# A change to a kernel

A Trainium2 kernel in raw Bass. Each change is traced through the code before it is run; then its result is given, and at the end why.

## The inputs

From the reference program:

~~~python
D_MODEL = 1024
BATCH = 1
SEQ = 256
DEPTH = 2
N_HEADS = 8
HEAD_DIM = 128
N_KV_HEADS = 2
ROPE_FRACTION_DIV = 4
ROPE_THETA = 500000.0
IDX_HEADS = 8
IDX_DIM = 64
TOPK_MAX = 256
Q_BLOCK = 128
CONF_WIDTH = D_MODEL
CONF_KERNEL = 31
SC_WIDTH = D_MODEL
SC_KERNEL = 3
FFN_DIM = 2816
FFN_KERNEL = 3
N_BRANCH = 3
NORM_EPS = 1e-6
Q_COLS = N_HEADS * HEAD_DIM
KV_COLS = N_KV_HEADS * HEAD_DIM
IQ_COLS = IDX_HEADS * IDX_DIM
IK_COLS = IDX_DIM
IW_COLS = IDX_HEADS
A_COLS = 2 * CONF_WIDTH
C_COLS = 3 * SC_WIDTH
G_COLS = N_BRANCH * D_MODEL
_IN_SIZES = (Q_COLS, KV_COLS, KV_COLS, IQ_COLS, IK_COLS, IW_COLS, A_COLS, C_COLS, G_COLS)
N_IN = sum(_IN_SIZES)
IN_SPLITS = tuple(sum(_IN_SIZES[:i + 1]) for i in range(len(_IN_SIZES) - 1))
CTX_LEN = 256
GRID_W = 64
HEAD_DIM_2 = D_MODEL // 16
N_FOURIER_GROUPS = 4
N_NA_HEADS = 4
N_GLA_HEADS = 4
N_GQA_HEADS = 4
N_GQA_KV_HEADS = 2
GQA_GROUP = N_GQA_HEADS // N_GQA_KV_HEADS
GLA_DK = HEAD_DIM_2 // 2
GLA_DV = HEAD_DIM_2
def setup_inputs(seed=0):
    out = dict(first_inputs(seed))
    for name, value in second_inputs(seed + 1).items():
        if name != "x":
            out[name + "_2"] = value
    return out
def setup_inputs(seed=0):
    import zlib
    import numpy as np
    out = dict(_drawn_inputs(seed))
    spreads = {}
    factors = {'q_norm_g': 6.402,
     'k_norm_g': 6.369,
     'conf_conv_b': 4.947,
     'conf_ln_b': 8.0,
     'ffn_conv_b': 4.998,
     'ctx_2': 2.877,
     'b_mod_2': 3.529,
     'na_q_norm_2': 8.0,
     'na_k_norm_2': 8.0,
     'na_rpb_2': 64.0,
     'gla_w_gate_f_2': 4.95,
     'gla_b_gate_f_2': 8.0,
     'gla_w_gate_b_2': 5.601,
     'gla_b_gate_b_2': 8.0,
     'gla_norm_2': 6.219,
     'gqa_q_norm_2': 8.0,
     'gqa_k_norm_2': 8.0}
    for name, (base, spread) in spreads.items():
        noise = np.random.default_rng([zlib.crc32(name.encode()), seed]).standard_normal(out[name].shape)
        drawn = base * np.exp(spread * noise) if base else spread * noise
        out[name] = jnp.asarray(drawn.astype(out[name].dtype))
    for name, factor in factors.items():
        out[name] = (out[name] * factor).astype(out[name].dtype)
    return out
~~~

## The kernel

This version passes the check below. Parts that the changes do not touch are left out, as marked.

~~~python
from contextlib import ExitStack
import numpy as np
import concourse.bass as bass
from concourse import mybir
from concourse.alu_op_type import AluOpType as ALU
ACT = mybir.ActivationFunctionType
F32 = mybir.dt.float32
I32 = mybir.dt.int32
AX_X = mybir.AxisListType.X
P = 128
D = 1024
KT = D // P
S = 256
TT = S // P
DEPTH = 2
HEADS, KV_HEADS, HD = 8, 2, 128
IDX_HEADS, IDX_DIM, TOP_K = 8, 64, 64
CONV_K, SC_K, FFN_K = 31, 3, 3
FFN = 2816
FT = FFN // P
EPS = 1e-6
NMOD = 9
# ... lines 23 to 25 left out
NEG = -1.0e30
TAKEN = -3.0e38
BANKS = 8
PACK = 12
BANK = 512
SLOTS = 4
GROUPS = ((0, 12), (12, 22))
# ... lines 33 to 36 left out
HALF = S // 2
FIRST = 2
# ... lines 39 to 46 left out
Q0, K0, V0, IQ0, IK0, IW0, A0, C0, G0 = np.cumsum([0] + _w)[:-1].tolist()
# ... lines 48 to 56 left out
P2 = {}
# ... lines 58 to 60 left out
    P2[_n] = _at
    _at += _c
P2_COLS = _at
CONST = {}
# ... lines 65 to 69 left out
    CONST[_n] = (_at, _c)
    _at += _c
CONST_COLS = _at
def shape_constants():
# ... lines 74 to 76 left out
    row = np.arange(P)
# ... lines 78 to 113 left out
    c["level"] = np.concatenate([x * 1.0 for x in levels], axis=1)
# ... lines 115 to 121 stand in the diff
    c["dft_d"] = np.concatenate([two(np.cos(a)), two(np.sin(a))], axis=1) / np.sqrt(S * HD2)
    c["sel"] = (row[:, None] % 32 == np.arange(2 * PACK)[None, :]) * 1.0
# ... lines 124 to 126 left out
    return np.concatenate([c[n] for n in CONST], axis=1).astype(np.float32)
def exchange(half):
    return [i + half if i < half else i - half if i < 2 * half else i for i in range(32)]
PIECES = NMOD * KT // 2
PACKS = PIECES // PACK
# ... lines 132 to 137 stand in the diff
        self.last_job = {}
# ... lines 139 to 149 left out
    def step(self, kind, l, *a):
        self.steps.append((kind, l, *a))
    def job(self, *name, chunk=None, on=None):
        self.number[name] = len(self.number)
        if on is not None:
            self.place.append(self.place[self.number[on]])
        else:
            b = self.next_bank % self.ring
            while b in self.held:
                b = (b + 1) % self.ring
            self.place.append((b, self.uses[b]))
            self.uses[b] += 1
            self.next_bank = b + 1
        if chunk is not None:
            if chunk not in self.last_job:
                self.chunks.append(chunk)
            self.last_job[chunk] = self.number[name]
    def hold(self, *name):
        self.held.add(self.place[self.number[name]][0])
    def release(self, *name):
        self.held.discard(self.place[self.number[name]][0])
# ... lines 171 to 179 left out
COLUMN_STEPS = 2 * NMOD * KT
FRONTS = 3
def column_turn(p, n):
    for _ in range(n):
        if p.columns < COLUMN_STEPS:
            p.step("modv", 0, p.columns // 2, p.columns % 2)
# ... lines 186 to 191 stand in the diff
        p.packed += 1
        p.step("mod_t", pack * PACK // PIECES, pack % (PIECES // PACK))
# ... lines 194 to 196 left out
def mod_step(p):
# ... lines 198 to 204 stand in the diff
        p.step("mod", l, c, p.late, p.uses[BANKS - 1])
        p.chunks.append(("mod", l, c))
# ... lines 207 to 209 left out
def plan_first(p, l):
    def mod(n):
# ... lines 212 to 234 left out
    for n in range(6):
        if n < 5:
# ... lines 237 to 246 stand in the diff
    conv = [(i, n) for i in range(KT) for n in range(4)]
# ... lines 248 to 261 left out
    units = [(h, t) for h in range(HEADS) for t in range(TT)]
# ... lines 263 to 302 left out
    while conv:
# ... lines 304 to 318 stand in the diff
    for i in range(KT):
# ... lines 320 to 328 left out
    for i in range(FT + 1):
        if i < FT:
            p.step("up", l, i)
            p.job("up", l, i, 0, chunk=("up", l, i))
# ... lines 333 to 339 stand in the diff
    parts = [(g, j) for g in range(len(GROUPS)) for j in range(KT // 2)]
# ... lines 341 to 353 left out
def at_banks(u):
# ... lines 355 to 362 stand in the diff
        for _ in range(n):
            mod_step(p)
# ... lines 365 to 371 stand in the diff
        p.job("spread2", l, n)
        mod(fill[n])
# ... lines 374 to 382 left out
    def fast_ffn(w, n):
# ... lines 384 to 388 left out
        for e, part in enumerate(parts):
# ... lines 390 to 396 left out
            for q in FIRST_ORDER if e == 0 else range(PROD):
# ... lines 398 to 403 stand in the diff
    p.job("gate_in", l, chunk=("w2", l, "gk"))
# ... lines 405 to 425 left out
    def value(t):
        p.step("vp", l, t)
        p.job("vp", l, t, chunk=("w2", l, "v"))
# ... lines 429 to 431 left out
    def gate_r(i):
        p.step("rp", l, i)
        p.job("rp", l, i, chunk=("w2", l, "glar"))
# ... lines 435 to 451 left out
        for hd in range(4):
            p.job("g_lv", l, s, hd, lp)
    def gla_scores(s, one, two, three=None):
        p.step("g_x", l, s)
# ... lines 456 to 466 stand in the diff
        for pr in range(2):
            p.step("g_o", l, s, pr)
            p.job("g_o", l, s, pr)
# ... lines 470 to 476 stand in the diff
            p.job("g_n", l, s, pr)
    s_first = 0 if last else 1
# ... lines 479 to 491 left out
    if last:
# ... lines 493 to 498 left out
        value(1)
        gla_keys()
# ... lines 501 to 509 stand in the diff
# ... lines 510 to 524 left out
# ... lines 525 to 538 stand in the diff
        for b in range(2):
            p.job("at", l, n, b)
    def out_front(i):
# ... lines 542 to 568 stand in the diff
            p.job("at_o", l, n // 2 - 2)
    if last:
# ... lines 571 to 586 left out
def build(nc, a, out):
# ... lines 588 to 593 left out
    job = plan.number
    steps = plan.steps
    with ExitStack() as ctx:
        def sb(name, cols):
            return ctx.enter_context(nc.sbuf_tensor(name, [P, cols], F32))
        def sem(name):
            return ctx.enter_context(nc.semaphore(name))
        psum = ctx.enter_context(nc.psum_tensor("psum", [P, BANKS, BANK], F32))
        consts = sb("consts", CONST_COLS)
        par1 = sb("par1", DEPTH * P1_COLS)
        par2 = sb("par2", DEPTH * P2_COLS)
        ring = sb("ring", SLOTS * SLOT)
        xz = sb("xz", KT * 2 * S)
        hh = sb("hh", KT * 2 * S)
# ... lines 608 to 612 left out
        def const(name):
            at, n = CONST[name]
            return consts[:, at:at + n]
        ident, ones, ones64 = const("ident"), const("ones"), const("ones64")
# ... lines 617 to 625 left out
        mod = mods[:, :].rearrange("p (l f s) -> p l f s", l=DEPTH, s=2)
        gw = gate_w[:, :].rearrange("p (l d c) -> p l d c", l=DEPTH, d=2)
        first = 2 * P
        eps_c, spare_c, spare_v = small[:, 0:1], small[:, 6:7], small[:, 7:8]
        craw = small[:, 24:40].rearrange("p (k s) -> p k s", s=2)
        stat = small[:, 1:8]
        class Carve:
            def __init__(self, base=0):
                self.at = base
            def __call__(self, *dims):
                n = int(np.prod(dims))
                v = arena[:, self.at:self.at + n]
                self.at += n
                assert self.at <= ARENA, self.at
                if len(dims) == 2:
                    v = v.rearrange("p (a b) -> p a b", a=dims[0])
                if len(dims) == 3:
                    v = v.rearrange("p (a b c) -> p a b c", a=dims[0], b=dims[1])
                if len(dims) == 4:
                    v = v.rearrange("p (a b c d) -> p a b c d", a=dims[0], b=dims[1], c=dims[2])
                return v
# ... lines 647 to 650 left out
        sq1 = wide[:, 24 * S:32 * S].rearrange("p (k t) -> p k t", k=KT)
# ... lines 652 to 661 left out
        rs = c(S)
        sd = c(S)
        after_norm = c.at
        qk_t = c(HEADS + KV_HEADS, S)
        merged = qk_t
        v_tok = c(TT, KV_HEADS * HD)
        iq_t = c(5, S)
        iw_s = c(TT, IDX_HEADS)
        aval = c(KT, S)
        aconv = c(KT, S)
# ... lines 672 to 749 left out
# ... lines 750 to 758 stand in the diff
        mixt = h
# ... lines 760 to 765 stand in the diff
        product_done = sem("product_done")
        bank_free = [sem(f"bank{b}_free") for b in range(BANKS)]
        loaded = [sem(f"slot{s}_loaded") for s in range(SLOTS)]
        x_in, x_in2, ones_in = sem("x_in"), sem("x_in2"), sem("ones_in")
        par_in, inputs_in, gate_w_in = sem("par_in"), sem("inputs_in"), sem("gate_w_in")
        norm_inverse = sem("norm_inverse")
        context_in = sem("context_in")
        bias_in = sem("bias_in")
# ... lines 774 to 776 left out
        rows_in = [sem("rows0_in"), sem("rows1_in")]
        c_rows_in, c_rows_ready, row_summed, late_consts_in = (sem("c_rows_in"), sem("c_rows_ready"), sem("row_summed"),
                                                               sem("late_consts_in"))
        scalar_step, vector_step = sem("scalar_step"), sem("vector_step")
        x_squared, h_ready = sem("x_squared"), sem("h_ready")
        qk_normed, qk_roped, idx_roped, idx_summed = sem("qk_normed"), sem("qk_roped"), sem("idx_roped"), sem("idx_summed")
        conv_done, centered, c_squared, ln_scaled, conf_ready = (sem("conv_done"), sem("centered"), sem("c_squared"),
                                                                 sem("ln_scaled"), sem("conf_ready"))
# ... lines 785 to 790 stand in the diff
        n_normed, n_roped = sem("n_normed"), sem("n_roped")
        gate_abs, gate_log, decay_log = sem("gate_abs"), sem("gate_log"), sem("decay_log")
        exponents, decays, decayed = sem("exponents"), sem("decays"), sem("decayed")
        gla_ready = sem("gla_ready")
        bias_ready = sem("bias_ready")
        wsum_ready, hsum_ready, asum_ready = sem("wsum_ready"), sem("hsum_ready"), sem("asum_ready")
        gate_silu, up7_done, residual_added = sem("gate_silu"), sem("up7_done"), sem("residual_added")
# ... lines 798 to 803 left out
        def bank(j):
            return psum[:, bank_of(j), :]
        def freed(j):
            return plan.place[j][1] + 1
        def produced(eng, j):
            eng.wait_ge(product_done, j + 1)
        def evacuated(eng, j):
            eng.wait_ge(bank_free[bank_of(j)], freed(j))
        def last_job(kind, l, *rest):
            return job[(kind, l, *rest)]
        def rows(w):
            return w.rearrange("(k p) n -> p k n", p=P)
        def pieces(name):
            kind, l = name[:2]
            cols = []
            if kind in ("qk", "v", "iq", "a", "c", "g"):
                w = rows(a["w_in"][l])
                i = name[2] if len(name) > 2 else 0
# ... lines 822 to 830 stand in the diff
                    cols = [(C0 + D + P * i, P), (C0 + 2 * D + P * i, P), (C0 + P * i, P)]
                elif kind == "g":
                    cols = [(G0 + 256 * i, 256)]
                src = [(w, c0, n) for c0, n in cols]
            elif kind in ("sc_out", "att_out", "conf_out", "wo", "out"):
                w = {"sc_out": "w_sc_out", "att_out": "w_attn_out", "conf_out": "w_conf_out", "wo": "w_o",
                     "out": "w_out_2"}[kind]
                src = [(rows(a[w][l]), 256 * name[2], 256)]
# ... lines 839 to 901 left out
        def sums_of(l, w):
            return FT // 2 * (l if w == FIRST else DEPTH)
        half_names = list(plan.halves)
# ... lines 905 to 914 stand in the diff
# ... lines 915 to 931 left out
        def gla_buffers(s, pr):
            cols = slice(s * S, (s + 1) * S)
# ... lines 934 to 939 left out
        def toeplitz(eng, l):
            rpb = a["na_rpb_2"]
            for hd in range(4):
# ... lines 943 to 949 stand in the diff
# ... lines 950 to 993 left out
        def _(pool):
# ... lines 995 to 998 left out
            pool.dma_start(consts[:, first:late_at], a["consts"][:, first:late_at]).then_inc(inputs_in, 16)
            pool.dma_start(par2[:, :].rearrange("p (l c) -> p l c", l=DEPTH),
                           a["par2"].rearrange("l p c -> p l c")).then_inc(inputs_in, 16)
            for q in range(4):
                pool.dma_start(gw[32 * q:32 * q + 32], a["gate_w"].rearrange("l d r c -> r l d c")).then_inc(gate_w_in, 16)
            c_src = a["c_rows"]
            pool.wait_ge(product_done, job[("aval", 0, 0)] + 1)
# ... lines 1006 to 1011 stand in the diff
                if kind == "modv" and r[1] == 1 and r[0] + 2 < NMOD * KT:
                    pool.wait_ge(row_summed, 2 * r[0] + 2)
                    load_row_tile(r[0] + 2)
                if kind == "mod_b":
                    pool.wait_ge(row_summed, COLUMN_STEPS)
                    pool.dma_start(consts[:, late_at:], a["consts"][:, late_at:]).then_inc(late_consts_in, 16)
# ... lines 1018 to 1020 left out
                elif kind == "norm2" and tokens(l, r[0]) > S:
                    n = r[0]
                    for k in range(KT):
# ... lines 1024 to 1029 stand in the diff
                    toeplitz(pool, l)
        @block.scalar
        def _(act):
            n_step = [0]
            def do(ins, s=None, v=None):
                if s is None:
                    n_step[0] += 1
                    s, v = scalar_step, n_step[0]
                ins.then_inc(s, 1)
                act.wait_ge(s, v)
            def free(ins, j):
                do(ins, bank_free[bank_of(j)], freed(j))
# ... lines 1042 to 1048 left out
            for kind, l, *r in steps:
# ... lines 1050 to 1081 left out
                elif kind == "qss":
# ... lines 1083 to 1087 left out
                    free(nc.scalar.activation(sdb[:, i % 2, :], bank(j)[:, 0:S], ACT.Sqrt, scale=1.0 / HD, bias=eps_c), j)
# ... lines 1089 to 1095 stand in the diff
                    if i >= 2:
# ... lines 1097 to 1141 left out
                    free(nc.scalar.activation(gates[:, r[0], :], bank(j)[:, 0:S], ACT.Sigmoid), j)
# ... lines 1143 to 1159 stand in the diff
                           conf_ready, KT * l + k + 1)
# ... lines 1161 to 1185 left out
                elif kind == "norm2":
                    n = r[0]
                    T = tokens(l, n)
# ... lines 1189 to 1265 left out
                elif kind == "np":
                    n, i = r
                    j = job[("np", l, n)]
                    T = n_tokens(l, i)
# ... lines 1270 to 1274 left out
                elif kind == "nss":
                    n, i = r
                    j = job[("nss", l, n)]
                    T = n_tokens(l, i)
# ... lines 1279 to 1396 left out
        def _(dve):
            n_step = [0]
            def do(ins, s=None, v=None):
                if s is None:
                    n_step[0] += 1
                    s, v = vector_step, n_step[0]
                ins.then_inc(s, 1)
                dve.wait_ge(s, v)
            def free(ins, j):
                do(ins, bank_free[bank_of(j)], freed(j))
# ... lines 1407 to 1424 left out
            for kind, l, *r in steps:
# ... lines 1426 to 1450 left out
                elif kind == "qrot":
                    m = r[0]
                    pair, turned = qk_t[0:32, 2 * m:2 * m + 2, :], qn[0:32]
                    cos, sin = (const(c)[0:32].rearrange("p (a t) -> p a t", a=1).to_broadcast([32, 2, S])
                                for c in ("cos_q", "sin_q"))
                    do(nc.vector.stream_shuffle(turned, pair, exchange(HD // 8)))
# ... lines 1457 to 1466 stand in the diff
                    do(nc.vector.stream_shuffle(tmp, iraw[:, i % 2, :], exchange(IDX_DIM // 8)))
                    do(tt(dst, iraw[:, i % 2, :], const("cos_i"), ALU.mult))
                    do(tt(tmp, tmp, const("sin_i"), ALU.mult))
                    do(tt(dst, dst, tmp, ALU.add), idx_roped, 5 * l + i + 1)
                elif kind == "idx":
                    t, hd = r
# ... lines 1473 to 1478 stand in the diff
                        ins = stt(score[:, t, 0:nk], rel[:, hd % 2, 0:nk], w, score[:, t, 0:nk], ALU.mult, ALU.add)
# ... lines 1480 to 1595 left out
                elif kind == "modv":
# ... lines 1597 to 1599 left out
                    if s == 0:
# ... lines 1601 to 1606 stand in the diff
                    do(tt(mod[:, l], mod[:, l], b.to_broadcast([P, NMOD * KT, 2]), ALU.add))
# ... lines 1608 to 1633 left out
                elif kind == "spread2":
                    n = r[0]
                    T = tokens(l, n)
# ... lines 1637 to 1766 left out
                elif kind == "out":
                    i = r[0]
                    T = x_only(l)
# ... lines 1770 to 1785 left out
                elif kind == "nss":
                    n, i = r
                    j = job[("nss", l, n)]
                    T = n_tokens(l, i)
# ... lines 1790 to 1861 left out
                elif kind == "g_d":
                    s, pr = r
# ... lines 1864 to 1867 left out
                elif kind == "g_w":
# ... lines 1869 to 1884 stand in the diff
# ... lines 1885 to 1906 left out
        def _(pe):
            mm = nc.tensor.matmul
            def begin(j):
                if freed(j) > 1:
                    pe.wait_ge(bank_free[bank_of(j)], freed(j) - 1)
                return bank(j)
            def arrived(name):
                pe.wait_ge(loaded[slot_of[name]], ready_at[name])
                return weights(name)
            def done(ins):
                ins.then_inc(product_done, 1)
            def project(j, w, c0, src, T, rows_=P, ready=None):
                o = begin(j)
                kt = w.shape[1]
                for k in range(kt):
                    if ready:
                        pe.wait_ge(ready[0], ready[1] + ready[2] * (k + 1))
                    ins = mm(o[0:rows_, 0:T], w[:, k, c0:c0 + rows_], src[:, k, 0:T], start=(k == 0), stop=(k == kt - 1))
                done(ins)
            def project_tok(j, w, c0, n, t):
                o = begin(j)
# ... lines 1928 to 1933 stand in the diff
# ... lines 1934 to 1938 left out
            for kind, l, *r in steps:
# ... lines 1940 to 1950 left out
                elif kind == "qk":
                    i = r[0]
                    project(job[("qk", l, i)], arrived(("qk", l, i // 2)), P * (i % 2), h, S,
                            ready=(h_ready, 2 * l * KT, 1) if i == 0 else None)
                elif kind == "qss":
                    i, j = r[0], job[("qss", l, r[0])]
# ... lines 1957 to 1968 stand in the diff
                    p0 = 64 * (hd % 2)
# ... lines 1970 to 1994 left out
                elif kind == "att_o":
# ... lines 1996 to 1999 left out
# ... lines 2000 to 2017 stand in the diff
# ... lines 2018 to 2021 left out
                    src = {"sc_out": scv, "att_out": attn, "conf_out": aconv, "wo": merged}[kind]
                    project(job[(kind, l, i)], arrived((kind, l, i // 2)), P * (i % 2), src, S,
                            ready=tiles.get(kind) if i == 0 else None)
# ... lines 2025 to 2060 left out
                elif kind == "norm2":
                    n = r[0]
                    T = tokens(l, n)
# ... lines 2064 to 2185 left out
                elif kind == "nss":
                    n, i = r
                    T = n_tokens(l, i)
# ... lines 2189 to 2296 left out
                elif kind == "at_s":
# ... lines 2298 to 2301 left out
                    c0, nk = (0, 2 * S) if s == 0 else (S, S)
# ... lines 2303 to 2309 stand in the diff
                        else:
                            p0, qi, ki = 64 * (hd // 2), 4 + hd % 2, 6
                        ins = mm(o[b][:, 0:nk], nq[p0:p0 + 64, qi, s * S + t * P:s * S + (t + 1) * P],
                                 nq[p0:p0 + 64, ki, c0:c0 + nk], start=True, stop=not biased)
                        if not biased:
# ... lines 2315 to 2321 stand in the diff
                    u = mix_units(l == DEPTH - 1)[n]
# ... lines 2323 to 2337 left out
                elif kind == "at_o":
# ... lines 2339 to 2344 left out
                    for n, kt in enumerate(tiles):
                        for b, hd in enumerate(hds):
                            p0 = 64 * (hd % 2)
                            vc = hd * HD2 if kk == "na" else 256 + (hd // 2) * HD2
# ... lines 2349 to 2363 stand in the diff
                        o, order = bank(job[("out", l, i)]), rest
# ... lines 2365 to 2375 stand in the diff
                    done(ins)
INPUTS = ["w_in", "w_attn_out", "w_conf_out", "w_sc_out", "w_o", "w_up", "w_down", "ffn1_w1_2", "ffn1_w3_2",
# ... lines 2378 to 2382 left out
def lay_out(inputs):
    i = {k: np.asarray(v) for k, v in inputs.items()}
    arrays = {n: np.ascontiguousarray(i[n]) for n in INPUTS}
# ... lines 2386 to 2391 stand in the diff
    arrays["par1"] = np.ascontiguousarray(np.concatenate(
# ... lines 2393 to 2408 left out
    arrays = lay_out(inputs)
# ... lines 2410 to 2414 left out
~~~

## The check

Each version is built for the chip and then run in the instruction-level simulator with its race detector on. The run must end, and the outputs must be finite and agree with the reference within bounds. A version can fail by a data race, a semaphore race, a deadlock, NaN or inf, wrong values, a read of memory that it has not written, or a refusal by the build. The simulator fills memory that was never written with NaN and refuses most reads of bytes that still belong to an earlier tile.

## Change 1, to the kernel above

~~~diff
--- before.py
+++ after.py
@@ -115,7 +115,8 @@
     t = np.arange(S)
     start = np.clip(t % 64 - 8, 0, 64 - 16)
     seen = (t[None, :] % 64 >= start[:, None]) & (t[None, :] % 64 < start[:, None] + 16)
-    c["window"] = np.where(seen, 0.0, NEG).reshape(TT, P, S).transpose(1, 0, 2).reshape(P, TT * S)
+    mirrored = np.where(seen, 0.0, NEG).reshape(TT, 2, 64, S)[:, :, ::-1].reshape(TT, P, S)
+    c["window"] = mirrored.transpose(1, 0, 2).reshape(P, TT * S)
     d = np.arange(HD2)
     a = 2 * np.pi * np.outer(d, d) / HD2
     two = lambda m: np.kron(np.eye(2), m)
@@ -132,6 +133,7 @@
 class Plan:
     def __init__(self):
         self.columns = 0
+        self.rows = 0
         self.steps = []
         self.number = {}
         self.chunks = []
@@ -186,6 +188,12 @@
             p.columns += 1
             if p.columns == COLUMN_STEPS:
                 p.step("mod_b", 0)
+def row_turn(p, turn):
+    if p.rows < 2 * PACK:
+        p.step("modw", DEPTH - 1, p.rows, turn)
+        p.rows += 1
+        if p.rows == 2 * PACK and turn:
+            p.step("mod_w", DEPTH - 1, turn)
 def mod_turn(p):
     if p.packed < p.pieces // PACK:
         pack = p.packed
@@ -198,7 +206,7 @@
     n = p.pieces
     if not p.late:
         mod_turn(p)
-    if n < DEPTH * PIECES:
+    if n < PIECES + PACK:
         l, c = n // PIECES, n % PIECES
         p.pieces += 1
         p.ring = BANKS - 1
@@ -237,10 +245,6 @@
             i = INDEX_ORDER[n]
             p.step("iq", l, n, i)
             p.job("iq", l, n, chunk=("iq", l, i // 2))
-        if n == 5:
-            for t in range(TT):
-                p.step("iw", l, t)
-                p.job("iw", l, t, chunk=("iq", l, 2))
         if n >= 1:
             p.step("irot", l, n - 1, INDEX_ORDER[n - 1])
     scores = [(t, h) for t in range(TT) for h in range(IDX_HEADS)]
@@ -304,15 +308,23 @@
         p.step("conv", l, *conv.pop(0))
     if l == 0:
         p.step("mod_c", l)
-    p.step("mean", l)
-    p.job("mean", l)
     for i in range(KT):
+        if i == 1:
+            p.step("mean_parts", l)
+            p.job("mean_parts", l)
+        elif i == 2:
+            p.step("mean", l)
+            p.job("mean", l)
         p.step("sc_out", l, i)
         p.job("sc_out", l, i, chunk=("sc_out", l, i // 2))
         column_turn(p, 1)
-    p.step("var", l)
-    p.job("var", l)
     for i in range(KT):
+        if i == 0:
+            p.step("var_parts", l)
+            p.job("var_parts", l)
+        elif i == 1:
+            p.step("var", l)
+            p.job("var", l)
         p.step("att_out", l, i)
         p.job("att_out", l, i, chunk=("att_out", l, i // 2))
         column_turn(p, 1)
@@ -333,7 +345,7 @@
             p.job("up", l, i, 1, chunk=("up", l, i))
         if i >= 1:
             p.step("up_act", l, i - 1)
-            if i < FT - 1:
+            if i < FT - 2:
                 column_turn(p, 2)
         if i == FT - 2:
             p.step("wsum", l, FIRST, "downh", 0, 0)
@@ -355,8 +367,8 @@
     return 2 if u[1] == 0 else 1
 def turn_pieces(last):
     if last:
-        return [1, 1, 1, 1, 1, 1, 1, 0, 0, 0, 0, 0]
-    return [1, 1, 1, 1, 0, 1, 0, 1, 1, 1, 0, 1, 0, 1, 0, 0, 0, 0, 0, 0]
+        return [0] * 12
+    return [0] * 20
 def plan_second(p, l):
     last = l == DEPTH - 1
     def mod(n):
@@ -365,7 +377,7 @@
     def norm(n):
         p.step("norm2", l, n)
         p.job("ss2", l, n)
-        fill = (1, 2, 0) if l else (1, 3, 1)
+        fill = (0, 0, 0) if l else (1, 3, 0)
         if fill[n]:
             mod(1)
         p.step("spread2", l, n)
@@ -398,6 +410,11 @@
                 p.job(*name, q, chunk=name)
             if e == 2:
                 mod_turn(p)
+            if e == 0:
+                p.rows = 0
+                p.step("mod_r", l, 2 * l + w)
+            else:
+                row_turn(p, 2 * l + w)
     fast_ffn(0, 0)
     norm(1)
     p.step("gate_in", l)
@@ -456,11 +473,17 @@
         for hd in range(4):
             p.job("g_x", l, s, hd)
         gla_level(s, 0)
+        if s == 0 and not last:
+            gla_norm(1)
+            p.step("g_d", l, 1, 0)
+            p.step("g_d", l, 1, 1)
         one()
         gla_level(s, 1)
         if three:
             two()
         gla_level(s, 2)
+        if s == 0:
+            flips()
         (three or two)()
         gla_level(s, 3)
     def gla_out(s):
@@ -470,7 +493,6 @@
     def flips():
         for hd in range(4):
             p.step("na_bias", l, hd)
-            p.job("flip", l, hd)
     def gla_norm(s):
         for pr in range(2):
             p.step("g_n", l, s, pr)
@@ -501,9 +523,7 @@
         fourier_cols(0)
         p.step("na_load", l)
         gla_state()
-        gla_scores(0, lambda: value(2), lambda: value(3), lambda: gate_r(0))
-        gate_r(1)
-        flips()
+        gla_scores(0, lambda: value(2), lambda: gate_r(0), lambda: gate_r(1))
     else:
         value(0)
         for part in (1, 2):
@@ -525,14 +545,7 @@
         fourier_cols(1)
         for part in (1, 2):
             p.step("g_mul", l, 0, part)
-        gla_scores(0, lambda: value(3), lambda: gate_r(0))
-        gla_norm(1)
-        p.step("g_d", l, 1, 0)
-        gate_r(1)
-        flips()
-        p.step("g_d", l, 1, 1)
-        p.step("g_w", l, 1, 0)
-        p.step("g_w", l, 1, 1)
+        gla_scores(0, lambda: gate_r(0), lambda: gate_r(1))
     units = mix_units(last)
     def scores(n):
         p.step("at_s", l, n)
@@ -542,27 +555,42 @@
         p.step("out_front", l, i)
         p.job("out_front", l, i, chunk=("out", l, i // 2))
         p.hold("out_front", l, i)
+    scores(0)
+    for b in range(2):
+        p.hold("at", l, 0, b)
     gla_out(0)
-    scores(0)
-    gla_norm(0)
+    p.step("at", l, 0)
     scores(1)
-    scale_at = {5: (0, 0), 7: (0, 1)} if last else {13: (0, 0), 15: (0, 1)}
+    for b in range(2):
+        p.hold("at", l, 1, b)
+    p.step("at", l, 1)
+    value(3)
+    for n in range(2):
+        for b in range(2):
+            p.release("at", l, n, b)
     for n in range(len(units) + 4):
         if n < len(units):
             if n >= 2:
                 scores(n)
-            p.step("at", l, n)
-        if n in scale_at:
-            p.step("g_d", l, *scale_at[n])
-            p.step("g_w", l, *scale_at[n])
+                p.step("at", l, n)
+        if n == len(units) - 1:
+            gla_norm(0)
         if 1 <= n <= len(units):
             p.step("at_n", l, n - 1)
-        if len(units) - 1 <= n < len(units) + 2:
+        if n in (2, 3) and not last:
+            p.step("g_w", l, 1, n - 2)
+        if n == len(units):
+            for pr in range(2):
+                p.step("g_d", l, 0, pr)
+                p.step("g_w", l, 0, pr)
+        if len(units) - 1 <= n <= len(units):
             out_front(n - len(units) + 1)
         if 2 <= n < len(units) + 2:
             p.step("at_t", l, n - 2)
             for b in range(at_banks(units[n - 2])):
                 p.job("at_t", l, n - 2, b)
+        if n == len(units) + 1:
+            out_front(2)
         mod(turn_pieces(last)[n])
         if n >= 4 and n % 2 == 0:
             p.step("at_o", l, n // 2 - 2)
@@ -750,9 +778,6 @@
         c = Carve(union)
         p2 = c(4, 2, 2 * S)
         pt2 = c(2, 2, 4, S)
-        c = Carve(after_norm)
-        nab = c(4, TT, S)
-        assert c.at <= after_norm + 4 * S * 2
         c = Carve(four_at)
         nab_raw = c(4, TT, S)
         stat2 = small[:, 8:24]
@@ -760,6 +785,7 @@
         late_at = CONST["level"][0]
         c_rows = consts[:, late_at:late_at + 2 * D].rearrange("p (s k) -> p s k", s=2)
         row_buf = mod_rows[:, 0:2 * D].rearrange("p (b k) -> p b k", b=2)
+        late_row = consts[:, CONST["cos_q"][0]:CONST["cos_q"][0] + D]
         row_product = arena[:, 40 * S:44 * S]
         spare = CONST["cos_q"][0]
         mixf = consts[:, spare:spare + 4 * S].rearrange("p (g t) -> p g t", g=2)
@@ -785,6 +811,8 @@
         max_ready, exp_done, p_normed = sem("max_ready"), sem("exp_done"), sem("p_normed")
         sc_ready, merged_ready = sem("sc_ready"), sem("merged_ready")
         up_seeded, up_silu, act_ready = sem("up_seeded"), sem("up_silu"), sem("act_ready")
+        late_row_in, late_row_ready = sem("late_row_in"), sem("late_row_ready")
+        late_rows_in, late_row_summed = [sem("late_rows0_in"), sem("late_rows1_in")], sem("late_row_summed")
         mod_taken, mod_moved = sem("mod_taken"), sem("mod_moved")
         x2_squared, x2_scaled, h2_ready = sem("x2_squared"), sem("x2_scaled"), sem("h2_ready")
         z_ready, residual_top = sem("z_ready"), sem("residual_top")
@@ -822,9 +850,9 @@
                 if kind == "qk":
                     cols = [(Q0 + 256 * i, 256)]
                 elif kind == "v":
-                    cols = [(V0, 256)]
+                    cols = [(V0, 256), (IW0, IDX_HEADS)]
                 elif kind == "iq":
-                    cols = [(IQ0 + 256 * i, 256)] if i < 2 else [(IK0, IDX_DIM), (IK0, IDX_DIM + IDX_HEADS)]
+                    cols = [(IQ0 + 256 * i, 256)] if i < 2 else [(IK0, IDX_DIM), (IK0, IDX_DIM)]
                 elif kind == "a":
                     cols = [(A0 + D + P * i, P), (A0 + P * i, P)]
                 elif kind == "c":
@@ -905,10 +933,10 @@
         def ffn_at(l, w):
             return 2 * l + w
         n_packs = -(-NMOD * KT // 2 // PACK)
-        mod_t_jobs = [None] + [job[("mod_t", DEPTH - 1, i)] for i in range(n_packs)]
+        mod_t_jobs = [None] + [job[("mod_t", DEPTH - 1, i)] for i in range(n_packs) if i == 0]
         part_at = {(st[1], st[2]): late_part if st[3] else mod_part for st in steps if st[0] == "mod_m"}
         def packs(l, i):
-            return i + 1
+            return [0].index(i) + 1
         def mod_count(l, i):
             return plan.last_mod[("mod", l, min(PACK * (i + 1), NMOD * KT // 2) - 1)]
         def unit_before(hd, t, d):
@@ -943,7 +971,8 @@
                 for row in range(4):
                     base = ((l * 4 + hd) * 15 + 7 - row) * 31 + 15 - 63
                     src = bass.AP(tensor=rpb.tensor, offset=base, ap=[[1, 64], [31, 4], [1, 64]])
-                    dst = nab_raw[64 * (row % 2):64 * (row % 2) + 64, hd, row // 2, :].rearrange("p (j c) -> p j c", j=4)
+                    p0 = 64 * ((row + hd) % 2)
+                    dst = nab_raw[p0:p0 + 64, hd, row // 2, :].rearrange("p (j c) -> p j c", j=4)
                     eng.dma_start(dst, src).then_inc(bias_in, 16)
         def squares(n):
             return sq_next if n and n % 2 == 0 else sq1
@@ -1006,6 +1035,8 @@
             pool.dma_start(c_rows, bass.AP(tensor=c_src.tensor, offset=0, ap=[[0, P], [D, 2], [1, D]])).then_inc(c_rows_in, 16)
             def load_row_tile(n):
                 pool.dma_start(row_buf[:, n % 2, :], a["w_mod_rows"][n * P:(n + 1) * P, :]).then_inc(rows_in[n % 2], 16)
+            def load_late_rows(w, n):
+                pool.dma_start(row_buf[:, n % 2, :], a["w_mod_late_rows"][(w // 2 * 2 * PACK + n) * P:(w // 2 * 2 * PACK + n + 1) * P, :]).then_inc(late_rows_in[n % 2], 16)
             load_row_tile(0)
             load_row_tile(1)
             for kind, l, *r in steps:
@@ -1024,6 +1055,22 @@
                         pool.wait_ge(x2_scaled, spread_count(l, n, k))
                         nc.gpsimd.tensor_scalar(h[:, k, S:2 * S], h[:, k, S:2 * S], mod[:, l, (3 * n + 1) * KT + k, 1:2],
                                                 mod[:, l, 3 * n * KT + k, 1:2], ALU.mult, ALU.add).then_inc(z_ready, 1)
+                elif kind == "mod_r":
+                    w = r[0]
+                    if w == 0:
+                        pool.wait_ge(row_summed, COLUMN_STEPS)
+                    else:
+                        pool.wait_ge(late_row_summed, 2 * PACK * w)
+                        if w == 1:
+                            produced(pool, job[("out", 0, KT - 1)])
+                    pool.dma_start(late_row, bass.AP(tensor=c_src.tensor, offset=w % 2 * D, ap=[[0, P], [1, D]])).then_inc(late_row_in, 16)
+                    load_late_rows(w, 0)
+                    load_late_rows(w, 1)
+                elif kind == "modw":
+                    n = r[0]
+                    if n + 2 < 2 * PACK:
+                        pool.wait_ge(late_row_summed, 2 * PACK * r[1] + n + 1)
+                        load_late_rows(r[1], n + 2)
                 elif kind == "na_load":
                     produced(pool, job[("four1", l, 0 if l == DEPTH - 1 else 1, TT - 1)])
                     pool.wait_ge(exponents, exp_count(l, 0, 0))
@@ -1089,7 +1136,9 @@
                 elif kind == "v":
                     j = job[("v", l, r[0])]
                     produced(act, j)
-                    free(nc.scalar.activation(v_tok[:, r[0], :], bank(j)[:, 0:256], ACT.Copy), j)
+                    do(nc.scalar.activation(v_tok[:, r[0], :], bank(j)[:, 0:256], ACT.Copy))
+                    free(nc.scalar.activation(iw_s[:, r[0], :], bank(j)[:, 256:256 + IDX_HEADS], ACT.Copy,
+                                              scale=IDX_HEADS ** -0.5 * IDX_DIM ** -0.5), j)
                 elif kind == "iq":
                     i, j = r[0], job[("iq", l, r[0])]
                     produced(act, j)
@@ -1143,17 +1192,24 @@
                 elif kind == "mod_c":
                     act.wait_ge(c_rows_in, 16)
                     do(nc.scalar.activation(c_rows, c_rows, ACT.Silu), c_rows_ready, 1)
+                elif kind == "mod_r":
+                    act.wait_ge(late_row_in, 16 * (r[0] + 1))
+                    do(nc.scalar.activation(late_row, late_row, ACT.Silu), late_row_ready, r[0] + 1)
+                elif kind in ("mean_parts", "var_parts"):
+                    j = job[(kind, l)]
+                    produced(act, j)
+                    free(nc.scalar.activation(sd[:, 0:S], bank(j)[:, 0:S], ACT.Copy), j)
                 elif kind == "mean":
                     j = job[("mean", l)]
                     produced(act, j)
-                    free(nc.scalar.activation(rs[:, 0:S], bank(j)[:, 0:S], ACT.Copy, scale=1.0 / D), j)
+                    free(nc.scalar.activation(rs[:, 0:S], bank(j)[:, 0:S], ACT.Copy, scale=1.0 / (32 * D)), j)
                     for k in range(KT):
                         act.wait_ge(centered, KT * l + k + 1)
                         do(nc.scalar.activation(sq1[:, k, :], aconv[:, k, :], ACT.Square), c_squared, KT * l + k + 1)
                 elif kind == "var":
                     j = job[("var", l)]
                     produced(act, j)
-                    free(nc.scalar.activation(sd[:, 0:S], bank(j)[:, 0:S], ACT.Sqrt, scale=1.0 / D, bias=eps_c), j)
+                    free(nc.scalar.activation(sd[:, 0:S], bank(j)[:, 0:S], ACT.Sqrt, scale=1.0 / (32 * D), bias=eps_c), j)
                     for k in range(KT):
                         act.wait_ge(ln_scaled, KT * l + k + 1)
                         do(nc.scalar.activation(aconv[:, k, :], aconv[:, k, :], ACT.Silu, bias=par("ln_b", l, k)),
@@ -1457,10 +1513,6 @@
                     do(tt(turned, turned, sin, ALU.mult))
                     do(tt(pair, pair, cos, ALU.mult))
                     do(tt(pair, pair, turned, ALU.add), qk_roped, (HEADS + KV_HEADS) // 2 * l + m + 1)
-                elif kind == "iw":
-                    j = job[("iw", l, r[0])]
-                    produced(dve, j)
-                    free(ts(iw_s[:, r[0], :], bank(j)[:, 0:IDX_HEADS], IDX_HEADS ** -0.5 * IDX_DIM ** -0.5, None, ALU.mult), j)
                 elif kind == "irot":
                     i, dst = r[0], iq_t[:, r[1], :]
                     evacuated(dve, job[("iq", l, i)])
@@ -1473,6 +1525,8 @@
                     j, n, nk = job[("idx", l, t, hd)], (l * TT + t) * IDX_HEADS + hd, P * (t + 1)
                     evacuated(dve, j)
                     w = iw_s[:, t, hd:hd + 1]
+                    if hd == 0:
+                        evacuated(dve, job[("v", l, t)])
                     if hd == 0:
                         ins = ts(score[:, t, 0:nk], rel[:, hd % 2, 0:nk], w, None, ALU.mult)
                     else:
@@ -1601,6 +1655,27 @@
                         dve.wait_ge(rows_in[n % 2], 16 * (n // 2 + 1))
                     do(stt(row_product, row_buf[:, n % 2, :], 1.0, c_rows[:, s, :], ALU.mult, ALU.mult,
                            accum_out=mod[:, l, n, s:s + 1]), row_summed, 2 * n + s + 1)
+                elif kind == "modw":
+                    n, w = r
+                    f, s = 2 * PACK * (1 + w // 2) + n, w % 2
+                    if n == 0:
+                        dve.wait_ge(late_row_ready, w + 1)
+                    dve.wait_ge(late_rows_in[n % 2], 16 * (PACK * w + n // 2 + 1))
+                    buf = row_buf[:, n % 2, :]
+                    do(stt(buf, buf, 1.0, late_row, ALU.mult, ALU.mult, accum_out=mod[:, l, f, s:s + 1]),
+                       late_row_summed, 2 * PACK * w + n + 1)
+                elif kind == "mod_w":
+                    n, i, cols = 2 * PACK, 1 + r[0] // 2, 2 if r[0] == 1 else 1
+                    f0 = n * i
+                    b0 = l * P2_COLS + P2["b_mod"] + f0
+                    m = mod[:, l, f0:f0 + n, 0:cols]
+                    b = par2[:, b0:b0 + n].rearrange("p (f s) -> p f s", s=1)
+                    do(tt(m, m, b.to_broadcast([P, n, cols]), ALU.add))
+                    m = mod[:, l, (3 * i + 1) * KT:(3 * i + 2) * KT, 0:cols]
+                    do(ts(m, m, 1.0, None, ALU.add))
+                    if i == 2:
+                        m = mod[:, l, (3 * i + 2) * KT:(3 * i + 3) * KT, 0:cols]
+                        do(ts(m, m, 0.5, None, ALU.mult))
                 elif kind == "mod_b":
                     b0 = l * P2_COLS + P2["b_mod"]
                     b = par2[:, b0:b0 + NMOD * KT].rearrange("p (f s) -> p f s", s=1)
@@ -1869,16 +1944,15 @@
                     s, pr = r
                     n = gla_index(l, s, pr)
                     evacuated(dve, job[("rp", l, pr)])
-                    produced(dve, job[("rp", l, 1)])
+                    produced(dve, job[("vp", l, 2 * TT - 1)])
                     _sq, raw_o, _sd = gla_buffers(s, pr)
                     do(tt(mixt[:, 4 + pr, s * S:(s + 1) * S], raw_o, r_t[:, pr, s * S:(s + 1) * S], ALU.mult),
                        gla_ready, n + 1)
                 elif kind == "na_bias":
                     at, _n = CONST["window"]
                     win = consts[:, at:at + TT * S].rearrange("p (t k) -> p t k", t=TT)
-                    j = job[("flip", l, r[0])]
-                    produced(dve, j)
-                    free(tt(nab[:, r[0]], bank(j).rearrange("p (t k) -> p t k", t=TT), win, ALU.add), j)
+                    dve.wait_ge(bias_in, 256 * (l + 1))
+                    do(tt(nab_raw[:, r[0]], nab_raw[:, r[0]], win, ALU.add), bias_ready, 4 * l + r[0] + 1)
                 elif kind == "at_s":
                     n = r[0]
                     m = at_index(l, n)
@@ -1928,6 +2002,14 @@
                 for k in range(KT):
                     ins = mm(o[:, 0:n], h[:, k, t * P:(t + 1) * P], w[:, k, c0:c0 + n], start=(k == 0), stop=(k == KT - 1))
                 done(ins)
+            def column_sums(j, src, ready, before):
+                o = begin(j)
+                for n in range(KT // 4):
+                    for g in range(4):
+                        pe.wait_ge(ready, before + 4 * n + g + 1)
+                        ins = mm(o[32 * g:32 * g + 32, 0:S], ones[:, 0:32], src[:, 4 * n + g, :],
+                                 start=(n == 0), stop=(n == KT // 4 - 1))
+                done(ins)
             def spread(j, n, T):
                 pe.wait_ge(norm_inverse, n + 1)
                 o, rows = begin(j), 32 * T // P
@@ -1957,12 +2039,10 @@
                     evacuated(pe, job[("qk", l, i)])
                     done(mm(begin(j)[:, 0:S], ones, sqb[:, i % 2, :], start=True, stop=True))
                 elif kind == "v":
-                    project_tok(job[("v", l, r[0])], arrived(("v", l)), 0, 256, r[0])
+                    project_tok(job[("v", l, r[0])], arrived(("v", l)), 0, 256 + IDX_HEADS, r[0])
                 elif kind == "iq":
                     n, i = r
                     project(job[("iq", l, n)], arrived(("iq", l, i // 2)), P * (i % 2), h, S)
-                elif kind == "iw":
-                    project_tok(job[("iw", l, r[0])], arrived(("iq", l, 2)), P, IDX_HEADS, r[0])
                 elif kind == "idx":
                     t, hd = r
                     nk = P * (t + 1)
@@ -2000,18 +2080,13 @@
                     o = begin(job[("att_o", l, hd)])
                     mm(o[:, 0:S], v_tok[:, 0, g * HD:(g + 1) * HD], pt[:, hd % 2, 0, :], start=True, stop=False)
                     done(mm(o[:, P:S], v_tok[:, 1, g * HD:(g + 1) * HD], pt[:, hd % 2, 1, P:S], start=False, stop=True))
-                elif kind == "mean":
-                    o = begin(job[("mean", l)])
-                    for k in range(KT):
-                        pe.wait_ge(conv_done, KT * l + k + 1)
-                        ins = mm(o[:, 0:S], ones, aconv[:, k, :], start=(k == 0), stop=(k == KT - 1))
-                    done(ins)
-                elif kind == "var":
-                    o = begin(job[("var", l)])
-                    for k in range(KT):
-                        pe.wait_ge(c_squared, KT * l + k + 1)
-                        ins = mm(o[:, 0:S], ones, sq1[:, k, :], start=(k == 0), stop=(k == KT - 1))
-                    done(ins)
+                elif kind == "mean_parts":
+                    column_sums(job[("mean_parts", l)], aconv, conv_done, KT * l)
+                elif kind == "var_parts":
+                    column_sums(job[("var_parts", l)], sq1, c_squared, KT * l)
+                elif kind in ("mean", "var"):
+                    evacuated(pe, job[(kind + "_parts", l)])
+                    done(mm(begin(job[(kind, l)])[:, 0:S], ones, sd[:, 0:S], start=True, stop=True))
                 elif kind in ("sc_out", "att_out", "conf_out", "wo"):
                     i = r[0]
                     if kind == "sc_out":
@@ -2303,7 +2378,7 @@
                     o = [begin(job[("at", l, n, b)]) for b in range(2)]
                     biased = kk == "na" and s == 0
                     if biased:
-                        evacuated(pe, job[("flip", l, 3)])
+                        pe.wait_ge(bias_ready, 4 * l + 4)
                     for b, hd in enumerate(hds):
                         if kk == "na":
                             p0, qi, ki = 64 * (hd % 2), hd // 2, 2 + hd // 2
@@ -2315,7 +2390,11 @@
                             done(ins)
                     if biased:
                         for b, hd in enumerate(hds):
-                            done(mm(o[b][:, 0:S], ident, nab[:, hd, t, :], start=False, stop=True))
+                            for half in range(2):
+                                p0 = 64 * ((half + hd) % 2)
+                                ins = mm(o[b][64 * half:64 * half + 64, 0:S], const("flip")[p0:p0 + 64, p0:p0 + 64],
+                                         nab_raw[p0:p0 + 64, hd, t, :], start=False, stop=True)
+                            done(ins)
                 elif kind == "at_t":
                     n = r[0]
                     m = at_index(l, n)
@@ -2349,15 +2428,12 @@
                             ins = mm(o[p0:p0 + 64, 0:S], vtok[:, kt, vc:vc + HD2], pt2[:, r[0] % 2, b, n, :],
                                      start=(n == 0), stop=(n == len(tiles) - 1))
                     done(ins)
-                elif kind == "na_bias":
-                    pe.wait_ge(bias_in, 256 * (l + 1))
-                    done(mm(begin(job[("flip", l, r[0])]), const("flip"), nab_raw[:, r[0]], start=True, stop=True))
                 elif kind in ("out", "out_front"):
                     i = r[0]
                     n = len(mix_units(l == DEPTH - 1))
                     T = x_only(l)
                     w = arrived(("out", l, i // 2))
-                    front, rest = (0, 1, 4, 5, 6, 7), (2, 3)
+                    front, rest = (0, 1, 6, 7), (2, 4, 5, 3)
                     if kind == "out_front":
                         o, order = begin(job[("out_front", l, i)]), front
                     elif i < FRONTS:
@@ -2365,11 +2441,11 @@
                     else:
                         o, order = begin(job[("out", l, i)]), front + rest
                     for k in order:
-                        if kind == "out_front" and i == 0 and k == 4:
+                        if kind == "out" and i == 0 and k == 4:
                             pe.wait_ge(gla_ready, gla_count(l, True))
                         if kind == "out_front" and i == 0 and k == 6:
                             evacuated(pe, job[("at_o", l, n // 2 - 3)])
-                        if kind == "out" and i == 0:
+                        if kind == "out" and i == 0 and k in (2, 3):
                             evacuated(pe, job[("at_o", l, n // 2 - (2 if k == 2 else 1))])
                         src = mixf if k < 2 else mixt
                         ins = mm(o[:, 0:T], w[:, k, P * (i % 2):P * (i % 2) + P], src[:, k, 0:T], start=(k == 0), stop=(k == 3))
@@ -2386,6 +2462,7 @@
     arrays["x"] = np.ascontiguousarray(i["x"][0].T)
     arrays["ctx"] = np.ascontiguousarray(i["ctx_2"][0].T)
     arrays["w_mod_rows"] = np.ascontiguousarray(i["w_mod_2"][0].T)
+    arrays["w_mod_late_rows"] = np.ascontiguousarray(i["w_mod_2"][1].T[2 * PACK * P:])
     arrays["w_mod_late"] = np.ascontiguousarray(i["w_mod_2"][1])
     arrays["c_rows"] = np.ascontiguousarray(np.stack([i["c_2"][0], i["c_ctx_2"]], axis=0))
     arrays["c2"] = np.ascontiguousarray(np.stack([i["c_2"][0], i["c_ctx_2"]], axis=1))
~~~

### Trace

1. Hunks in order.
- `window`: rows reversed inside each 64-block.
- `Plan.rows`, `row_turn`: new steps `modw`, `mod_w`; `mod_step` stops at PIECES + PACK = 48.
- `iw` step and job removed; the `v` weights gain 8 columns, the third `iq` chunk loses 8.
- `mean`/`var` split by `mean_parts`/`var_parts`; `sd` reused.
- `column_turn` in the up loop stops one trip earlier; `turn_pieces` and `fill` shrink.
- `fast_ffn` adds `mod_r`/`row_turn`; `flips`, `gla_norm(1)`, `value(3)`, `g_w`, `out_front(2)` move; at banks are held.
- `nab` and the flip jobs go; `nab_raw` is biased in place and flipped in the score accumulation.
- `late_row` over `cos_q`; semaphores `late_row_in`, `late_row_ready`, `late_rows_in`, `late_row_summed`.
- The order of `out` becomes (0,1,6,7), (2,4,5,3); array `w_mod_late_rows` is added.

2. Window and flip. The load uses `base = ... + 7 - row) * 31 + 15 - 63` with partition step 1, so partition p of a block holds query column 63 - p. The mirrored window has that same row order. Odd heads swap blocks through `p0 = 64 * ((row + hd) % 2)`; `seen` depends only on `t % 64`, so the window is equal in both blocks and tiles. The matmul takes `half` from `p0 = 64 * ((half + hd) % 2)`: hd=1, half=0 reads partitions 64–127, where row 0 was put. The use of `[p0:p0+64, p0:p0+64]` needs `flip` to be block-diagonal. Its definition is left out, but the old code kept row%2 at its own block through the full flip, which implies it.

3. Does the accumulation survive two partial writes? The score matmul has `start=True, stop=not biased` over 512 columns and 128 partitions. The two bias matmuls have `start=False` into partitions 0–63 and 64–127, columns 0:256. The Trainium skill says a matmul without the first flag adds where the bit is set, and the score set it in all four quadrants. The products are 1 × value and 0 × -1e30, both finite.

4. Row tiles: for hd=0 the score uses rows 0–63, bias half 1 uses rows 64–127, and both write one bank. The Trainium skill's PSUM page warns that different row tiles must not write one bank at the same time, with the measured collision in one bank × quadrant. The two halves are in different quadrants. Half 1 and its own score share quadrants 2–3, but between them stand the other head's score on half 1's row tile, and half 0 on the score's row tile. Matmuls start and complete in program order, but overlap of the row tiles is not excluded by a semaphore. One `done(ins)` per bank after half 1 covers half 0 by that same completion order, and the job count stays one per b.

5. Bias synchronisation. Four heads × four rows × 16 = 256, and the vector engine waits `bias_in, 256 * (l + 1)`. It increments to `4 * l + r[0] + 1`; PE waits `4 * l + 4`. For layer 1 the reload follows `produced(pool, job[("four1", l, ...)])`, and PE reaches that product after layer 0's scores. Now `nab_raw` must live through all `at_s` steps with s == 0, where before it died at the flip. Whether `four_at` meets `union` (p2, pt2) is in lines left out.

6. `v` and `iw`. `project_tok(..., 0, 256 + IDX_HEADS, ...)` writes 264 of 512 columns; 8 × 264 = 2112 slot floats is below the `c` chunk's 8 × 384. The scalar engine writes `iw_s` and then frees the bank, so `evacuated(dve, job[("v", l, t)])` at `hd == 0` covers both tiles, t=0 and t=1. The place of `v` in the plan is left out. The scale is the same product as before, and the `iq` last chunk still gives 128 columns.

7. `column_sums`: g=0..3 writes partitions 32g..32g+31, with start at n=0 and stop at n=1. The zero region is per bank × quadrant, so the four groups do not clear each other. Each quadrant holds 32 equal rows; the second matmul with `ones` sums 32 × total, and `1.0 / (32 * D)` undoes it. `sd`: the scalar engine writes it after `produced`, PE reads it after `evacuated(pe, job[(kind + "_parts", l)])`, and `var_parts` rewrites it after the scalar engine has waited for `mean`'s product. An earlier vector read of `sd` reaches the scalar engine through `conv_done` and PE if the vector engine posts it; that producer is left out. Ordered on what is printed.

8. Columns. The up loop gives trips 1..19 instead of 1..20, so 38 columns per layer. `mod_b` needs 144, and `mod_r` waits `row_summed, COLUMN_STEPS`. Other `column_turn` calls are in lines left out, so the slack cannot be counted. The same holds for the 12 pieces that pack 0 of layer 1 needs.

9. Late rows, turn w. `late_rows_in[n % 2]` wants `16 * (PACK * w + n // 2 + 1)`. With w=0: n=0 gives 16, n=1 gives 16 on the other semaphore, n=12 gives 112, n=23 gives 192. With w=1, n=0 it gives 208, after 12 loads per buffer. The pool loads n+2 only after `late_row_summed` 24w+n+1, so a buffer is free and its earlier load has landed. Row offsets run to (24+23+1)·128 = 6144 = 9216 - 3072 rows, exactly the array. The in-place `stt(buf, buf, ...)` writes each element where it was read.

10. `late_row` overlaps `mixf`, as both start at `cos_q`. Turn 0 follows all 144 row sums. Turn 1 waits for layer 0's last `out`. Turn 2 waits 48 sums, and layer 1's `mixf` comes later through norm, PE and evacuation. What of turn 3? The wait exists only for `w == 1`, and `mod_w` with r[0]=3 would add the bias to column 0 of i=2 twice. It exists only if layer 1 calls `fast_ffn(1, ...)`. The plan's end has `if last:` with lines 571–586 left out, so the call is not visible; `cols` 2 for turn 1 and 1 otherwise fits turns 0–2 only. It stays open and cannot be counted as a fault.

11. `mod_w`: turn 1 completes i=1 for both columns before layer 1's `norm(1)`; turn 2 completes i=2, column 0, which is all that x-only tokens need. The number of e trips (25 or more needed for 24 rows) is left out. Whether `mod_rows` also serves the `mod` pieces while `row_buf` is loaded is left out as well.

12. Held banks. `scores(0)` and `scores(1)` hold four banks until `value(3)`, so `g_o` jobs take others and PE cannot wait on an `at` evacuation that the scalar engine reaches only later. At least three banks remain.

13. `mixt = h`: `g_w` now waits `vp` 3, which comes after both `gate_r` and is the last projection of h there. `at_o` products come later still in PE order. `gla_norm(0)` late still precedes its `g_d`/`g_w` at n == len(units).

14. `out`: `out_front` reads 0,1,6,7 with the wait on `at_o` n//2-3, index 1 (8 units) or 5 (16), issued one trip before. `out` i=0 waits at k=2, at k=4 on `gla_ready`, and at k=3, the last in order and the one with stop.

15. Weighing: every printed count agrees. The open points are the third `fast_ffn` turn, the lifetime of `nab_raw` and the column total, all in lines left out. The riskiest new access is the DMA into `late_row` over `mixf`, closed for turn 1 by `produced(pool, job[("out", 0, KT - 1)])`. A pass is forecast; if it fails, a data race there or on `nab_raw` is likeliest.

Verdict before the run: it passes the check (chance of passing: 71 in 100).

### Result

The version passed the check. It also gave the right result on a Trainium2 chip.

## Why change 1 passed

A near version failed with a data race:

~~~text
RaceCondition: Single-core race (core 0)
READ(hh) without proper synchronization with prior op WRITE(hh) which is DVE instruction #2439, but this READ is only synchronized with DVE instructions through #2438.
Prior Instruction I-11094 : DVE TensorTensor wait:S[product_done]>=873 out=[dt.float32@hh_set+2304:[[4096, 128], [1, 256]]] in=[dt.float32@arena_set+24066:[[25064, 128], [1, 256]], dt.float32@arena_set+4864:[[25064, 128], [1, 256]]] op=AluOpType.mult  update:S[gla_ready]++1
[cut]
~~~

From that version to this one:

~~~diff
--- before.py
+++ after.py
@@ -547,6 +547,4 @@
             p.step("g_mul", l, 0, part)
         gla_scores(0, lambda: gate_r(0), lambda: gate_r(1))
-        p.step("g_w", l, 1, 0)
-        p.step("g_w", l, 1, 1)
     units = mix_units(last)
     def scores(n):
@@ -580,4 +578,6 @@
         if 1 <= n <= len(units):
             p.step("at_n", l, n - 1)
+        if n in (2, 3) and not last:
+            p.step("g_w", l, 1, n - 2)
         if n == len(units):
             for pr in range(2):
@@ -1945,5 +1945,5 @@
                     n = gla_index(l, s, pr)
                     evacuated(dve, job[("rp", l, pr)])
-                    produced(dve, job[("rp", l, 1)])
+                    produced(dve, job[("vp", l, 2 * TT - 1)])
                     _sq, raw_o, _sd = gla_buffers(s, pr)
                     do(tt(mixt[:, 4 + pr, s * S:(s + 1) * S], raw_o, r_t[:, pr, s * S:(s + 1) * S], ALU.mult),
~~~

`mixt = h`, so each `g_w` overwrites columns of `hh` that the value projections read. The change moves `value(3)` from inside `gla_scores`, ahead of both `gate_r`, to after `scores(1)`. Before the change, `job[("rp", l, 1)]` was the later product, so waiting on it covered `vp` 3 as well. After the move it does not.

The passing version waits for `produced(dve, job[("vp", l, 2 * TT - 1)])`, that is `vp` 3, and issues the s=1 steps at `n in (2, 3)`.

The near version kept the `rp` 1 wait, and issued `g_w` for s=1 right after `gla_scores`, ahead of `value(3)` in the plan. The message names I-11094, with `product_done` >= 873, writing `hh_set+2304` for 256 columns. 2304 = 4·512 + 256, which is s=1, pr=0, and the increment is `gla_ready`. The reader is cut off; likely it is the `vp` 3 matmul, whose k=4 slice is columns 2432 to 2559, inside the write.

The deciding rule comes from the code (the alias) and the message: nothing orders that read with the write. Ordering alone would not help if the write came first, because `vp` 3 would then use overwritten h; that is not run.

The trace in hindsight. Step 13 decided it: `g_w` waits for `vp` 3, the last projection of h there. It rested on printed lines, though step 15 ranked the DMA into `late_row` as riskier. The numbers recount: 144 row sums, 48 pieces, 38 columns, 192 and 208 on the row semaphores, 6144 rows, `at_o` index 1 or 5. Steps 2, 5, 6, 7, 8, 10 and 11 left points to unseen lines. The simulator pass settles the lifetime of `nab_raw`, the column count and the missing harm from turn 3 of `fast_ffn` (the one that step 15 calls third), if layer 1 makes it, for this build. Step 4's overlap of row tiles is not excluded by a semaphore; the correct chip run showed no harm from it.

To carry over. When a projection is moved later and its input buffer is reused under another name, check that every write into the alias waits for the projection that is now last, and is issued after it in the plan.
